# Grouping of the hidden-dimension blocks in the first feed-forward layer, over latent and context tokens

A Trainium2 kernel in Tile, reviewed for correctness before it was run.

## The reference

~~~python
import math
import jax, jax.numpy as jnp
from jax import lax
import numpy as np
D_MODEL = 1024
BATCH = 1
SEQ = 512
DEPTH = 2
GRID_W = 64
CTX_LEN = 256
N_MIXERS = 2
FF_HIDDEN = 2816
RW_HEAD = 64
RW_HEADS = D_MODEL // RW_HEAD
DECAY_LORA = 64
AAA_LORA = 64
GATE_LORA = 160
HY_N_FILT = 2
HY_BANDS = 16
HY_EMB = 2 * HY_BANDS + 1
HY_HID = 64
HY_FAST_DECAY = 0.3
HY_SLOW_DECAY = 1.5
HY_TARGET = 1e-2
NORM_EPS = 1e-6
GN_EPS = 64e-5
N_RWKV = (DEPTH + N_MIXERS - 1) // N_MIXERS
N_HYENA = DEPTH // N_MIXERS
kernel_name = 'hybrid_rwkv7_hyena_diffusion_block'
F32 = jnp.float32
def _rmsnorm(x, g):
    x32 = x.astype(F32)
    y = x32 * lax.rsqrt(jnp.mean(x32 * x32, axis=-1, keepdims=True) + NORM_EPS) * g.astype(F32)
    return y.astype(x.dtype)
def _pre(x, g, shift, scale):
    return _rmsnorm(x, g) * (1 + scale) + shift
def _swiglu(h, w_gu, w_down):
    gate, up = jnp.split(h @ w_gu, 2, axis=-1)
    return (jax.nn.silu(gate) * up) @ w_down
def _grid_shift(h):
    B, T, D = h.shape
    rows = T // GRID_W
    q = D // 4
    g = jnp.pad(h.reshape(B, rows, GRID_W, D), ((0, 0), (1, 1), (1, 1), (0, 0)))
    out = jnp.concatenate([g[:, 1:-1, :-2, :q], g[:, 1:-1, 2:, q:2 * q],
                           g[:, :-2, 1:-1, 2 * q:3 * q], g[:, 2:, 1:-1, 3 * q:]], axis=-1)
    return out.reshape(B, T, D)
def _seq_shift(h):
    q = h.shape[-1] // 4
    p = jnp.pad(h, ((0, 0), (1, 1), (0, 0)))
    prev, nxt = p[:, :-2], p[:, 2:]
    return jnp.concatenate([prev[..., :q], nxt[..., q:2 * q], prev[..., 2 * q:3 * q], nxt[..., 3 * q:]], axis=-1)
def _both(a):
    return jnp.stack([a, jnp.flip(a, axis=1)])
def _fb(a):
    return jnp.stack([a[0], jnp.flip(a[1], axis=1)])
def _wkv_scan(S0, w, k, v, kk, ka, r=None):
    tm = lambda a: jnp.moveaxis(a, 2, 0)
    xs = (tm(w), tm(k), tm(v), tm(kk), tm(ka)) + (() if r is None else (tm(r),))
    def step(S, inp):
        w_t, k_t, v_t, kk_t, ka_t = inp[:5]
        sa = jnp.einsum('dbhvk,dbhk->dbhv', S, kk_t)
        S = S * w_t[..., None, :] - sa[..., None] * ka_t[..., None, :] + v_t[..., None] * k_t[..., None, :]
        if r is None:
            return S, None
        return S, jnp.einsum('dbhvk,dbhk->dbhv', S, inp[5])
    S, y = lax.scan(step, S0, xs)
    return S, (None if y is None else jnp.moveaxis(y, 0, 2))
def _rwkv7_sequence(h, shifted, S0, p, with_out):
    (mix, w_rkv, w_o, w0, w1, w2, a0, a1, a2, g1, g2, k_k, k_a, r_k, ln_g, ln_b) = p
    B, T, D = h.shape
    heads = lambda a: a.reshape(a.shape[:-1] + (RW_HEADS, RW_HEAD)).astype(F32)
    xm = h[None] + (shifted - h)[None] * mix[:, None, None, :]
    xr, xw, xk, xv, xa, xg = xm
    k = xk @ w_rkv[1]
    vh = heads(xv @ w_rkv[2])
    w_pre = w0[:, None, None, :] + jnp.einsum('nbtr,nrd->nbtd', jnp.tanh(jnp.einsum('btd,ndr->nbtr', xw, w1)), w2)
    decay = jnp.exp(-jnp.exp(-jax.nn.softplus(-w_pre.astype(F32)) - 0.5))
    a = jax.nn.sigmoid((a0[:, None, None, :] + jnp.einsum('nbtr,nrd->nbtd', jnp.einsum('btd,ndr->nbtr', xa, a1), a2)).astype(F32))
    ah = heads(a)
    kk = heads(k * k_k)
    kk = kk / jnp.maximum(jnp.sqrt(jnp.sum(kk * kk, axis=-1, keepdims=True)), 1e-12)
    k_dir = heads(k)[None] * (1 + (ah - 1) * heads(k_a))
    ka = kk[None] * ah
    rh = heads(xr @ w_rkv[0]) if with_out else None
    S, y = _wkv_scan(S0, _fb(heads(decay)), _fb(k_dir), _both(vh), _both(kk), _fb(ka),
                     None if rh is None else _both(rh))
    if not with_out:
        return None, S
    y = y[0] + jnp.flip(y[1], axis=1)
    mu = jnp.mean(y, axis=-1, keepdims=True)
    var = jnp.mean(jnp.square(y - mu), axis=-1, keepdims=True)
    y = (y - mu) * lax.rsqrt(var + GN_EPS) * heads(ln_g) + heads(ln_b)
    k_bonus = 0.5 * (k_dir[0] + k_dir[1])
    y = y + jnp.sum(rh * k_bonus * r_k.astype(F32), axis=-1, keepdims=True) * vh
    g = jax.nn.sigmoid(xg @ g1) @ g2
    return (y.reshape(B, T, D).astype(h.dtype) * g) @ w_o, S
def _conv3(u, w, b):
    up = jnp.pad(u, ((0, 0), (1, 1), (0, 0)))
    return up[:, :-2] * w[0] + up[:, 1:-1] * w[1] + up[:, 2:] * w[2] + b
def _hyena_filters(L, f_w1, f_b1, f_freq, f_w2, f_b2, f_w3, deltas):
    f32 = lambda a: a.astype(F32)
    t = jnp.linspace(0.0, 1.0, L, dtype=F32)[:, None]
    ang = (2 * math.pi / L) * jnp.arange(L, dtype=F32)[:, None] * jnp.linspace(1e-4, HY_BANDS - 1, HY_BANDS, dtype=F32)[None]
    z = jnp.concatenate([t, jnp.cos(ang), -jnp.sin(ang)], axis=-1)
    hid = jnp.sin(f32(f_freq[0]) * (z @ f32(f_w1) + f32(f_b1)))
    hid = jnp.sin(f32(f_freq[1]) * (hid @ f32(f_w2) + f32(f_b2)))
    filt = (hid @ f32(f_w3)).reshape(L, HY_N_FILT, -1)
    return filt * jnp.exp(-t[:, :, None] * jnp.abs(f32(deltas)))
def _fftconv(u, filt, bias):
    L = u.shape[1]
    n = 2 * L
    y = jnp.fft.irfft(jnp.fft.rfft(u, n=n, axis=1) * jnp.fft.rfft(filt, n=n, axis=0)[None], n=n, axis=1)[:, :L]
    return y + u * bias.astype(F32)
def _hyena_sequence(h, p):
    (w_in, conv_w, conv_b, f_w1, f_b1, f_freq, f_w2, f_b2, f_w3, deltas, bias, w_out) = p
    L = h.shape[1]
    u = _conv3(h @ w_in, conv_w, conv_b).astype(F32)
    x1, x2, v = jnp.split(u, 3, axis=-1)
    filt = _hyena_filters(L, f_w1, f_b1, f_freq, f_w2, f_b2, f_w3, deltas)
    z = x1 * _fftconv(v, filt[:, 0], bias[0])
    z = x2 * _fftconv(z, filt[:, 1], bias[1])
    return z.astype(h.dtype) @ w_out
def setup_inputs(seed: int = 0) -> dict:
    key = jax.random.key(seed)
    ks = iter(jax.random.split(key, 64))
    nrm = lambda shape, s: jax.random.normal(next(ks), shape, F32) * s
    uni = lambda shape, lo, hi: jax.random.uniform(next(ks), shape, F32, lo, hi)
    D, F, NR, NH = D_MODEL, FF_HIDDEN, N_RWKV, N_HYENA
    max_decay = math.log(HY_TARGET) / HY_FAST_DECAY
    min_decay = math.log(HY_TARGET) / HY_SLOW_DECAY
    deltas = jnp.broadcast_to(jnp.linspace(min_decay, max_decay, D, dtype=F32), (NH, HY_N_FILT, D)) + nrm((NH, HY_N_FILT, D), 0.05)
    return {
        'x': nrm((BATCH, SEQ, D), 1.0),
        'c': nrm((BATCH, D), 1.0),
        'ctx': nrm((BATCH, CTX_LEN, D), 1.0),
        'c_ctx': nrm((D,), 1.0),
        'mod_w': nrm((DEPTH, D, 9 * D), 0.5 * D ** -0.5),
        'mod_b': nrm((DEPTH, 9 * D), 0.02),
        'norm_g': 1.0 + nrm((DEPTH, 3, D), 0.02),
        'ffn_w_gu': nrm((DEPTH, 2, D, 2 * F), D ** -0.5),
        'ffn_w_down': nrm((DEPTH, 2, F, D), F ** -0.5),
        'rw_mix': uni((NR, 6, D), 0.0, 1.0),
        'rw_w_rkv': nrm((NR, 3, D, D), D ** -0.5),
        'rw_w_o': nrm((NR, D, D), D ** -0.5),
        'rw_w0': uni((NR, 2, D), -6.5, -1.0),
        'rw_w1': nrm((NR, 2, D, DECAY_LORA), D ** -0.5),
        'rw_w2': nrm((NR, 2, DECAY_LORA, D), 0.5 * DECAY_LORA ** -0.5),
        'rw_a0': nrm((NR, 2, D), 0.1),
        'rw_a1': nrm((NR, 2, D, AAA_LORA), D ** -0.5),
        'rw_a2': nrm((NR, 2, AAA_LORA, D), 0.5 * AAA_LORA ** -0.5),
        'rw_g1': nrm((NR, D, GATE_LORA), D ** -0.5),
        'rw_g2': nrm((NR, GATE_LORA, D), GATE_LORA ** -0.5),
        'rw_k_k': 0.85 + nrm((NR, D), 0.02),
        'rw_k_a': 1.0 + nrm((NR, D), 0.02),
        'rw_r_k': nrm((NR, RW_HEADS, RW_HEAD), 0.1),
        'rw_ln_g': 1.0 + nrm((NR, D), 0.02),
        'rw_ln_b': nrm((NR, D), 0.02),
        'hy_w_in': nrm((NH, D, 3 * D), D ** -0.5),
        'hy_conv_w': nrm((NH, 3, 3 * D), 3 ** -0.5),
        'hy_conv_b': nrm((NH, 3 * D), 0.02),
        'hy_f_w1': nrm((NH, HY_EMB, HY_HID), HY_EMB ** -0.5),
        'hy_f_b1': nrm((NH, HY_HID), 0.1),
        'hy_f_freq': 1.0 + nrm((NH, 2, HY_HID), 0.02),
        'hy_f_w2': nrm((NH, HY_HID, HY_HID), HY_HID ** -0.5),
        'hy_f_b2': nrm((NH, HY_HID), 0.1),
        'hy_f_w3': nrm((NH, HY_HID, HY_N_FILT * D), 0.003),
        'hy_deltas': deltas,
        'hy_bias': nrm((NH, HY_N_FILT, D), 0.1),
        'hy_w_out': nrm((NH, D, D), D ** -0.5),
        'final_g': 1.0 + nrm((D,), 0.02),
    }
def reference(x, c, ctx, c_ctx, mod_w, mod_b, norm_g, ffn_w_gu, ffn_w_down,
              rw_mix, rw_w_rkv, rw_w_o, rw_w0, rw_w1, rw_w2, rw_a0, rw_a1, rw_a2, rw_g1, rw_g2,
              rw_k_k, rw_k_a, rw_r_k, rw_ln_g, rw_ln_b,
              hy_w_in, hy_conv_w, hy_conv_b, hy_f_w1, hy_f_b1, hy_f_freq, hy_f_w2, hy_f_b2, hy_f_w3,
              hy_deltas, hy_bias, hy_w_out, final_g):
    B = x.shape[0]
    rw = (rw_mix, rw_w_rkv, rw_w_o, rw_w0, rw_w1, rw_w2, rw_a0, rw_a1, rw_a2, rw_g1, rw_g2,
          rw_k_k, rw_k_a, rw_r_k, rw_ln_g, rw_ln_b)
    hy = (hy_w_in, hy_conv_w, hy_conv_b, hy_f_w1, hy_f_b1, hy_f_freq, hy_f_w2, hy_f_b2, hy_f_w3,
          hy_deltas, hy_bias, hy_w_out)
    last_rec = ((DEPTH - 1) // N_MIXERS) * N_MIXERS
    xl, xc = x, ctx
    for i in range(DEPTH):
        ctx_live, ctx_full = i <= last_rec, i < last_rec
        ml = [m[:, None, :] for m in jnp.split(jax.nn.silu(c) @ mod_w[i] + mod_b[i], 9, axis=-1)]
        mc = jnp.split(jax.nn.silu(c_ctx) @ mod_w[i] + mod_b[i], 9) if ctx_live else None
        xl = xl + 0.5 * ml[2] * _swiglu(_pre(xl, norm_g[i, 0], ml[0], ml[1]), ffn_w_gu[i, 0], ffn_w_down[i, 0])
        if ctx_live:
            xc = xc + 0.5 * mc[2] * _swiglu(_pre(xc, norm_g[i, 0], mc[0], mc[1]), ffn_w_gu[i, 0], ffn_w_down[i, 0])
        hl = _pre(xl, norm_g[i, 1], ml[3], ml[4])
        hc = _pre(xc, norm_g[i, 1], mc[3], mc[4]) if ctx_live else None
        j = i // N_MIXERS
        if i % N_MIXERS == 0:
            p = tuple(a[j] for a in rw)
            S0 = jnp.zeros((2, B, RW_HEADS, RW_HEAD, RW_HEAD), F32)
            yc, S_ctx = _rwkv7_sequence(hc, _seq_shift(hc), S0, p, ctx_full)
            yl, _ = _rwkv7_sequence(hl, _grid_shift(hl), S_ctx, p, True)
        else:
            p = tuple(a[j] for a in hy)
            yl = _hyena_sequence(hl, p)
            yc = _hyena_sequence(hc, p) if ctx_full else None
        xl = xl + ml[5] * yl
        if ctx_full:
            xc = xc + mc[5] * yc
            xc = xc + 0.5 * mc[8] * _swiglu(_pre(xc, norm_g[i, 2], mc[6], mc[7]), ffn_w_gu[i, 1], ffn_w_down[i, 1])
        xl = xl + 0.5 * ml[8] * _swiglu(_pre(xl, norm_g[i, 2], ml[6], ml[7]), ffn_w_gu[i, 1], ffn_w_down[i, 1])
    return _rmsnorm(xl, final_g)
_first_inputs = setup_inputs
def setup_inputs(seed=0):
    import zlib
    import numpy as np
    out = dict(_first_inputs(seed))
    spreads = {}
    factors = {'norm_g': 6.502,
     'rw_w1': 38.732,
     'rw_w2': 38.203,
     'rw_a0': 8.0,
     'rw_k_k': 200.0,
     'rw_k_a': 8.0,
     'rw_ln_g': 200.0,
     'rw_ln_b': 200.0,
     'hy_w_in': 5.912,
     'hy_conv_w': 6.42,
     'hy_conv_b': 200.0,
     'hy_f_w1': 8.0,
     'hy_f_b1': 8.0,
     'hy_f_freq': 8.0,
     'hy_f_w2': 7.179,
     'hy_f_b2': 8.0,
     'hy_f_w3': 7.433,
     'hy_deltas': 8.0,
     'hy_bias': 8.0,
     'hy_w_out': 6.175,
     'final_g': 19.947,
     'ctx': 8.0,
     'c_ctx': 8.0,
     'rw_w0': 4.526}
    for name, (base, spread) in spreads.items():
        noise = np.random.default_rng([zlib.crc32(name.encode()), seed]).standard_normal(out[name].shape)
        drawn = base * np.exp(spread * noise) if base else spread * noise
        out[name] = __import__('jax').numpy.asarray(drawn.astype(out[name].dtype))
    for name, factor in factors.items():
        out[name] = (out[name] * factor).astype(out[name].dtype)
    return out
_drawn_inputs = setup_inputs
def setup_inputs(seed=0):
    import zlib
    import numpy as np
    out = dict(_drawn_inputs(seed))
    spreads = {}
    factors = {'rw_k_k': 5.633, 'rw_ln_g': 3.742, 'rw_ln_b': 3.847, 'final_g': 2.704}
    for name, (base, spread) in spreads.items():
        noise = np.random.default_rng([zlib.crc32(name.encode()), seed]).standard_normal(out[name].shape)
        drawn = base * np.exp(spread * noise) if base else spread * noise
        out[name] = __import__('jax').numpy.asarray(drawn.astype(out[name].dtype))
    for name, factor in factors.items():
        out[name] = (out[name] * factor).astype(out[name].dtype)
    return out
~~~

## The kernel before

This version passed the check below.

Parts that the change does not touch are left out, as marked.

~~~python
import math
from contextlib import ExitStack
import numpy as np
import concourse.bass as bass
import concourse.tile as tile
from concourse import mybir
F32 = mybir.dt.float32
F32R = mybir.dt.float32r
I32 = mybir.dt.int32
AF = mybir.ActivationFunctionType
ALU = mybir.AluOpType
AX = mybir.AxisListType
PSUM = bass.MemoryType.PSUM
DRAM = bass.MemoryType.DRAM
P = 128
D = 1024
DT = D // P
F = 2816
FT = F // P
TL = 512
TC = 256
TA = TL + TC
NP = 4
RING = 10
RKT = 15
NG = 1
GEND = 36
LA = 11
LDA = 1
SVB = 5
KLB = 2
ET = mybir.EngineType
MS = {ET.PE, ET.DVE}
NPREP = 1.3
MXP = 2
MK = {ET.DVE, ET.Activation}
MKN = (2, 2, 2, 2, 0, 3, 3, 2)
MKO = 5
KW = 5
PQ = 3
WPOOL = True
PB = 2
BF16 = mybir.dt.bfloat16
NVEC = 2
NL = 0
ML = {ET.PE, ET.DVE, ET.Pool}
NZ = 4
NLD = 2
FIRST = {"AG", "KK", "Bc", "L", "Dl"}
NBG = (1, 1, 2)
READY = {39: (4, 5), 43: (3, 6), 47: (7,)}
ZB = 8
THIRD = (2, 3, 6, 7, 9, 10, 12, 13)
HFS = 2
GB = 3
HSK = 3
NI = ((3, 3, 3), (2, 2, 3), (3, 3, 3), (3, 3, 3))
IO, UQ, O1, O2 = 6, 3, 1, 0
NC = TA // 64
LAT = (0, TL, "l")
CTX = (TL, TC, "c")
HALVES = [(0, TL // 2, "l"), (TL // 2, TL // 2, "l")]
_PV = (
# ... lines 64 to 72 left out
PVI = {n: i * DT for i, n in enumerate(_PV)}
NPV = len(_PV) * DT
# ... lines 75 to 94 left out
CST = {}
# ... lines 96 to 124 left out
def hyena_constants():
    L = TL
# ... lines 127 to 137 left out
def host_arrays(I):
    I = {k: np.asarray(v) for k, v in I.items()}
    A = {}
# ... lines 141 to 170 left out
    A = {k: np.ascontiguousarray(a) for k, a in A.items()}
# ... lines 172 to 174 left out
class Norm:
# ... lines 176 to 178 left out
    def tile(self, tag, shape, h, bufs=1):
        return self.K.gnp.tile(shape, F32, tag=f"{tag}{h}", name=self.K.nm(tag), bufs=bufs)
    def sq(self, h, m):
# ... lines 182 to 184 left out
        if self.acc[h] is None:
            self.acc[h] = self.tile("nacc", [P, w], h)[:, :w]
            nc.scalar.activation(self.acc[h], src, AF.Square)
        else:
            q = self.tile("nsq", [P, max(w for _, w, _ in self.segs)], "", 2)[:, :w]
            nc.scalar.activation(q, src, AF.Square)
            nc.vector.tensor_add(self.acc[h], self.acc[h], q)
    def stat(self, h):
# ... lines 193 to 199 left out
        v, y, t = (self.tile(n, [P, nt], h) for n in ("nv", "ny", "nt"))
# ... lines 201 to 203 left out
    def bcast(self, h):
# ... lines 205 to 213 left out
        self.pb[h] = self.tile("nacc", [P, w], h)[:, :w]
# ... lines 215 to 221 left out
    def parts(self, pool, h, m, hi, lo):
# ... lines 223 to 225 left out
        t = pool.tile([P, 512], F32, tag="nx", name=self.K.nm("nx"))[:, :w]
# ... lines 227 to 233 left out
class K:
    def __init__(self, tc, A, ctx):
# ... lines 236 to 240 left out
        self.dram = ctx.enter_context(tc.tile_pool(name="scratch", bufs=1, space=DRAM))
        self.bg = []
        self.uid = 0
    def pool(self, name, bufs, ctx=None):
        return (ctx or self.ctx).enter_context(self.tc.tile_pool(name=name, bufs=bufs))
    def psum(self, cx, bufs=8):
        self.psp = cx.enter_context(self.tc.tile_pool(name="psum", bufs=bufs, space=PSUM))
# ... lines 248 to 258 left out
    def ps(self, w=512):
        return self.psp.tile([P, 512], F32, tag="ps", name=self.nm("ps"))[:, :w]
    def const(self, name, shape, dt=F32):
        return self.cp.tile(shape, dt, tag=name, name=name)
# ... lines 263 to 306 left out
    def mod_raw(self, src, held=None):
        raw = self.modp.tile([P, D], F32, tag="mraw", name=self.nm("mraw"), bufs=self.nmod)
# ... lines 309 to 312 left out
    def mod_pe(self, i, k, whos=("l", "c")):
# ... lines 314 to 323 left out
        row = self.modp.tile([2, D], F32, tag="mrow", name=self.nm("mrow"))
# ... lines 325 to 331 left out
    def mod_rows(self, whos):
        nc = self.nc
        self.rows = {}
        for w in whos:
            t = self.rows[w] = self.modp.tile([P, D], F32, tag=f"mc{w}", name=self.nm("mc"))
# ... lines 337 to 339 left out
    def mod_dve(self, i, k, whos):
        nc = self.nc
        cols = {w: self.modp.tile([P, DT], F32, tag=f"mcol{w}", name=self.nm("mcol")) for w in whos}
        for m in range(DT):
            o = k * D + m * P
            raw = self.mod_raw(self.A["mod_wt"][i, o : o + P], self.begun)
            for j, w in enumerate(whos):
                dst = raw
                if j < len(whos) - 1:
                    dst = self.modp.tile([P, D], F32, tag="mprod", name=self.nm("mprod"))
# ... lines 350 to 377 left out
    def wfetch(self, n):
        while self.wplan and len(self.wq) < n:
            src, k, cols, rows = self.wplan.pop(0)
            raw = self.rawp.tile([P, 2048], F32, tag="raw", name=self.nm("raw"))[:rows, : k * cols]
# ... lines 382 to 384 left out
    def wload(self):
# ... lines 386 to 388 left out
        for a in range(0, n, nk):
            b = min(nk, n - a)
            hi = self.splp.tile([P, 1024], F32R, tag="whi", name=self.nm("whi"))[:rows, : b * cols]
            lo = self.splp.tile([P, 1024], F32R, tag="wlo", name=self.nm("wlo"))[:rows, : b * cols]
# ... lines 393 to 407 left out
    def rsqrt(self, pool, v, shape, bufs=None, tags=("rsy", "rst")):
        nc = self.nc
        y = pool.tile(shape, F32, tag=tags[0], name=self.nm("rsy"), bufs=bufs)
        t = pool.tile(shape, F32, tag=tags[1], name=self.nm("rst"), bufs=bufs)
# ... lines 412 to 421 left out
    def tail(self, n, xh, xl, post, nxt, later=None, mid=None):
        W = {}
# ... lines 424 to 453 left out
    def head(self, pool, tp, nrm, W):
        hh, hl = ([pool.tile([P, W], F32R, tag=f"{n}{m}", name=self.nm(n)) for m in range(DT)] for n in ("hh", "hl"))
# ... lines 456 to 482 left out
    def ffn(self, X, segs, i, s, f, parts, nrm, nxt, first=None):
        nc, tc = self.nc, self.tc
        W = sum(w for _, w, _ in segs)
        with ExitStack() as cx:
            self.psum(cx)
            self.raw_pool(cx)
            hp = self.pool("ffh", 1, cx)
            np_ = self.pool("ffn", 2, cx)
            self.splp = self.pool("spl", 3 if first else 6, cx)
            if first:
                first()
            dp = self.pool("ffd", 1, cx)
            tp = self.pool("fft", 2, cx)
# ... lines 496 to 511 left out
            def glu(pg, pu, a, b, o, w):
                sg = tp.tile([P, 512], F32, tag="sg", name=self.nm("sg"))[:, :w]
# ... lines 514 to 518 left out
            for n in parts:
                dh, dl = [], []
                for jp in range(j0, j0 + n, 2):
                    wg = self.wload()
                    wu = self.wload()
                    ab = [
                        [dp.tile([P, W], F32R, tag="d" + x, name=self.nm("d" + x), bufs=nb) for x in "hl"] for _ in range(2)
# ... lines 526 to 545 left out
                    if jp == 0 and self.bg:
                        self.mod_rows(("l", "c") if first else ("l",))
                    self.bg_step(4 if first and j0 == 0 else 2)
                j0 += n
                if j0 == sum(parts):
# ... lines 551 to 566 left out
    def scratch(self, name, shape):
        return self.dram.tile(shape, F32, tag=name, name=name)
# ... lines 569 to 579 left out
    def head_rows(self, pool, tag, ri, n, nt, pad):
        nc = self.nc
        out = pool.tile([48, nt * P], F32R, tag=tag, name=self.nm(tag), bufs=1)
# ... lines 583 to 595 left out
    def rwkv_proj(self, X, nrm, xclose):
        nc = self.nc
        A = self.A
        for m in range(DT):
            nc.sync.dma_start(self.S_x[m], X[m][:, :TL])
        with ExitStack() as cx:
            self.psq = cx.enter_context(self.tc.tile_pool(name="psq", bufs=PQ, space=PSUM))
# ... lines 603 to 606 left out
            raw = self.rawp.tile([P, 2048], F32, tag="raw", name=self.nm("raw"))[:48, :D]
# ... lines 608 to 614 left out
            h = [hp.tile([P, TA], F32, tag=f"h{m}", name=self.nm("h")) for m in range(DT)]
            self.sps = lambda w: self.psq.tile([P, 512], F32, tag="pq", name=self.nm("pq"))[:, :w]
            omix = hp.tile([P, 6 * DT], F32, tag="omix", name="omix")
# ... lines 618 to 649 left out
            def mix(j, W, pool):
                for m in range(DT):
                    t = pool.tile([P, TA], F32, tag="xm", name=self.nm("xm"))[:, :W]
                    mix_part(t, j, m, True, W > TL)
                    yield m, t
            def mixed(j, W):
                xh, xl = [], []
                for m, t in mix(j, W, ep):
                    a = xp.tile([P, TA], F32R, tag="xh", name=self.nm("xh"))[:, :W]
                    b = xp.tile([P, TA], F32R, tag="xl", name=self.nm("xl"))[:, :W]
# ... lines 660 to 662 left out
                return xh, xl
            def prod(ncols, xh, xl, segs, first=None):
                for c0 in range(0, ncols, 256):
                    cn = min(256, ncols - c0)
                    wh, wl = self.wload()
                    ccs = [slice(c1, min(c1 + P, cn)) for c1 in range(0, cn, P)]
                    ptss = first(wh, wl, ccs) if first and c0 == 0 else None
                    for q, cc in enumerate(ccs):
                        if ptss:
# ... lines 672 to 680 left out
                        yield (c0 + cc.start) // P, pts
            both, lat = [LAT, CTX], [LAT]
            order = ExitStack()
            def first(wh, wl, ccs):
# ... lines 685 to 687 left out
                for q, (o, w, _) in enumerate(both):
# ... lines 689 to 691 left out
                    def mix_(m):
                        ts[m] = ep.tile([P, TA], F32, tag="ev", name=self.nm("xf"), bufs=3)
# ... lines 694 to 719 left out
            def evac(pts, segs, tag, func=AF.Copy, rows=P, scale=1.0):
                t = ep.tile([P, TA], F32, tag="ev", name=self.nm(tag), bufs=3)[:rows]
# ... lines 722 to 724 left out
            def lora(xs, func, stack):
# ... lines 726 to 734 left out
                lo = ep.tile([P, TA], F32, tag="ev", name=self.nm("llo"), bufs=3)
                t2 = ep.tile([P, TA], F32, tag="ev", name=self.nm("ll2"), bufs=3)
# ... lines 737 to 742 left out
            xh, xl = (
                [xp.tile([P, TA], F32R, tag="x" + n, name=self.nm("x" + n)) for _ in range(DT)] for n in "hl"
# ... lines 745 to 748 left out
            for m, pts in prod(D, xh, xl, both, first):
# ... lines 750 to 765 left out
                sq = ep.tile([P, TA], F32, tag="ev", name=self.nm("sq"), bufs=3)
# ... lines 767 to 771 left out
            kn = self.midp.tile([P, 3, 96], F32, tag="kn", name="kn")
# ... lines 773 to 778 left out
            pad = ep.tile([P, TA], F32, tag="ev", name=self.nm("pad"), bufs=3)
# ... lines 780 to 795 left out
            for m, pts in prod(D, xh, xl, both):
# ... lines 797 to 805 left out
                vt = ep.tile([P, TA], F32, tag="ev", name=self.nm("vt"), bufs=3)
# ... lines 807 to 825 left out
    def rwkv_prep(self, bp):
        nc = self.nc
        cE = 0.5 * math.exp(-0.5)
        W = TA // 2
# ... lines 830 to 832 left out
        def ps(w):
            return self.psq.tile([P, 512], F32, tag="pq", name=self.nm("pq"))[:, :w]
        def T(tag, w=W, bufs=2):
            return bp.tile([P, W], F32, tag=tag, name=self.nm(tag), bufs=bufs)[:, :w]
        def lora2(m):
            raw = bp.tile([P, 4, P], F32, tag="l2r", name=self.nm("l2r"), bufs=1)
            hi = bp.tile([P, 4, P], F32R, tag="l2h", name=self.nm("l2h"), bufs=1)
            lo = bp.tile([P, 4, P], F32R, tag="l2l", name=self.nm("l2l"), bufs=1)
# ... lines 841 to 845 left out
        def front(s):
# ... lines 847 to 863 left out
            for d in range(2):
                q = bp.tile([P, nch, 65], F32, tag=f"q{d}", name=self.nm("q"))
# ... lines 866 to 880 left out
        def middle(s):
# ... lines 882 to 888 left out
            for d in range(2):
# ... lines 890 to 897 left out
                Ep = bp.tile([P, nch, 65], F32, tag="Ep", name=self.nm("Ep"), bufs=1)
# ... lines 899 to 903 left out
                if d == 0:
                    EA, ER, EK = Em[:, :, 0:64], Em[:, :nl, 1:65], Ep[:, :, 1:65]
                else:
                    EA, ER, EK = Ep[:, :, 1:65], Ep[:, :nl, 0:64], Em[:, :, 0:64]
                AR = bp.tile([P, nch, 2, 64], F32, tag="AR", name=self.nm("AR"), bufs=2)
# ... lines 909 to 914 left out
                KD = bp.tile([P, nch, 2, 64], F32, tag="KD", name=self.nm("KD"), bufs=2)
# ... lines 916 to 928 left out
        def back(s):
            m, wl, o = s["m"], s["wl"], s["o"]
            pt = ps(wl)
            rks = bp.tile([P, P], F32, tag="rks", name=self.nm("rks"), bufs=1)
# ... lines 933 to 954 left out
    def rwkv_scan(self, cx, po):
# ... lines 956 to 958 left out
        ysum = po.tile([P, DT, TL], F32, tag="ysum", name="ysum")
        selg = po.tile([P, 256], F32, tag="selg", name="selg")
        def T(shape, tag, bufs=1):
            return pools[tag not in FIRST].tile(shape, F32, tag=tag, name=self.nm(tag), bufs=bufs)
# ... lines 963 to 974 left out
        M = len(lines[0])
        def load(i):
# ... lines 977 to 981 left out
            AG = T([P, 2, 2, NP, 2, 64], "AG", RING)
            KK = T([P, 2, NP, 2, 64], "KK", 2)
# ... lines 984 to 1013 left out
        def keys(t, g, ci):
# ... lines 1015 to 1018 left out
            KT = t.setdefault("KT", {})[g, ci] = T([P, NP, 2, 64], "KT", 2)
# ... lines 1020 to 1031 left out
        def stage_a(t, g, ci, lead):
# ... lines 1033 to 1045 left out
            else:
                sc = self.psc.tile([P, NP, 2, 2, 64], F32, tag="sc", name=self.nm("sc"))
# ... lines 1048 to 1067 left out
        def lanes2(t):
            L = T([P, 32, 32], "L", 2)
# ... lines 1070 to 1142 left out
        def off2(t):
            lrs, hrs, lc, hc = halves(t["d"])
            XTc = t["XT"].rearrange("p c a t -> p (c a) t")
            NX = t["NX"]
# ... lines 1147 to 1152 left out
        S = {}
        pss, psy = ([self.pst.tile([P, 2, NP, 64], F32, tag=f"{n}{d}", name=f"{n}{d}", bufs=1) for d in range(2)] for n in ("pss", "psy"))
        def carry(t, g, ci):
            d, ch = t["d"], t["chs"][ci]
            SV = t["v"][g, ci]
# ... lines 1158 to 1168 left out
        def rhs(t, g, ci):
# ... lines 1170 to 1174 left out
            R = t["R"] = T([P, NP, 64], f"RHS{t['d']}", 1)
# ... lines 1176 to 1181 left out
        def solve(t, g, ci):
            SV, R = t["v"][g, ci], t["R"]
# ... lines 1184 to 1215 left out
        def gate():
            rows = (P, 32)
            raw = lambda: po.tile([P, 512], F32, tag="gr", name=self.nm("gr"))
            part = lambda tag, bufs: po.tile([P, 512], F32R, tag=tag, name=self.nm("gh"), bufs=bufs)
# ... lines 1220 to 1229 left out
            for m in range(DT):
# ... lines 1231 to 1233 left out
                wh, wl = (po.tile([P, 2 * P], F32R, tag="g" + x, name=self.nm("gw")) for x in "hl")
# ... lines 1235 to 1253 left out
        def post(chs, wp, tg):
# ... lines 1255 to 1257 left out
            w = lambda tag, bufs=1: wp.tile([P, DT, 64], F32, tag=tag + tg, name=self.nm(tag), bufs=bufs)
            def loads(c):
# ... lines 1260 to 1264 left out
                return v, gt
            first = loads(cs[0])
            sqs = []
            for j, y in enumerate(ys):
# ... lines 1269 to 1297 left out
            for j, y in enumerate(ys):
                v, gt = first if j == 0 else loads(cs[j])
                pt = self.ps()
                for i in range(2):
# ... lines 1302 to 1330 left out
        N = len(blocks)
# ... lines 1332 to 1422 left out
    def rwkv_out(self, X, w, nxt, ysum, post):
        nc = self.nc
        with ExitStack() as cx:
# ... lines 1426 to 1430 left out
            yh, yl = ([yp.tile([P, TL], F32R, tag=f"y{n}{m}", name=f"y{n}{m}") for m in range(DT)] for n in "hl")
# ... lines 1432 to 1454 left out
    def rwkv(self, X, nrm, xclose, newX):
        nc = self.nc
        with ExitStack() as cx:
            self.rwkv_scratch()
            mp = self.midp = self.pool("mid", 1, cx)
            self.rk32 = mp.tile([P, DT], F32, tag="rk32", name="rk32")
            nc.vector.tensor_scalar(self.rk32, self.pv("r_k"), 32.0, None, ALU.mult)
            self.omka = mp.tile([P, DT], F32, tag="omka", name="omka")
            nc.vector.tensor_scalar(self.omka, self.pv("k_a"), -0.5, 1.0, ALU.mult, ALU.add)
            self.hka = mp.tile([P, DT], F32, tag="hka", name="hka")
            nc.vector.tensor_scalar(self.hka, self.pv("k_a"), 0.5, None, ALU.mult)
            self.hkk = mp.tile([P, DT], F32, tag="hkk", name="hkk")
            nc.vector.tensor_scalar(self.hkk, self.pv("k_k"), 0.5, None, ALU.mult)
            self.hw0 = mp.tile([P, 2, DT], F32, tag="hw0", name="hw0")
            self.ha0 = mp.tile([P, 2, DT], F32, tag="ha0", name="ha0")
# ... lines 1470 to 1472 left out
            self.PC = mp.tile([P, DT, 2, NC], F32, tag="PC", name="PC")
            with ExitStack() as c2:
                mp = self.midp = self.pool("mid2", 1, c2)
                self.midw, self.mida = (
                    [mp.tile([P, TA], F32R, tag=f"{n}{d}", name=f"{n}{d}") for d in range(2)] for n in ("mw", "ma")
                )
                self.selT = mp.tile([48, D], F32R, tag="selT", name="selT")
                self.rwkv_proj(X, nrm, xclose)
            po = self.pool("post", 1, cx)
            with ExitStack() as c2:
                self.pst = c2.enter_context(self.tc.tile_pool(name="pstate", bufs=1, space=PSUM))
                self.psc = c2.enter_context(self.tc.tile_pool(name="pscore", bufs=1, space=PSUM))
# ... lines 1485 to 1491 left out
            X = newX()
# ... lines 1493 to 1496 left out
    def hyena_filters(self, fd, sp, mkwp, ps):
        nc = self.nc
        A = self.A
        TWO_PI = 2 * math.pi
# ... lines 1501 to 1503 left out
        MAGIC = 1.5 * 2**23
        LIM = float(np.nextafter(np.float32(math.pi), np.float32(0)))
        def load(n, shape):
            t = sp.tile(shape, F32, tag=n, name=n)
# ... lines 1508 to 1511 left out
        delt = sp.tile([P, 2 * D], F32, tag="delt", name="delt")
        nc.sync.dma_start(delt, A["delt"].to_broadcast([P, 2 * D]))
        nc.scalar.activation(delt, delt, AF.Abs)
        def sine(pt, j, tag):
            t = sp.tile([65, TL], F32, tag=tag, name=tag)
            a = t[:64]
            k = sp.tile([64, TL], F32, tag="sink", name=self.nm("sink"))
# ... lines 1519 to 1538 left out
        for n in range(2):
            for hf in range(2):
                co = n * D + hf * 512
                fh, fl = [], []
                for tt in range(4):
                    pt = ps()
                    nc.tensor.matmul(pt, h2[:, tt * P : (tt + 1) * P], fw3[:, co : co + 512], start=True, stop=True)
                    e = wp.tile([P, 512], F32, tag="e", name=self.nm("e"), bufs=2)
                    nc.scalar.activation(e, delt[:, co : co + 512], AF.Exp, scale=negt[:, tt : tt + 1])
                    nc.vector.tensor_mul(e, e, pt)
                    a = wp.tile([P, 512], F32R, tag=f"fh{tt}", name=self.nm("fh"))
                    b = wp.tile([P, 512], F32R, tag=f"fl{tt}", name=self.nm("fl"))
# ... lines 1551 to 1553 left out
                    if tt % 2:
                        yield
                first = {}
                for bl in range(2):
                    S = [self.S_G[n][hf][q][:, 2 * bl : 2 * bl + 2] for q in range(2)]
                    for im in range(2):
                        eo = []
                        for k in range(2):
# ... lines 1562 to 1564 left out
                            if bl == 0:
                                x = wp.tile([P, 512], F32, tag=f"eo{im}{k}", name=self.nm("eo"))
                                nc.scalar.copy(x, pt)
                                first[im, k] = x
                            else:
                                x = wp.tile([P, 512], F32, tag="g", name=self.nm("g"), bufs=GB)
                                nc.vector.scalar_tensor_tensor(
                                    x, first[1 - im, k], self.c("sgn" if im else "nsg"), pt, ALU.mult, ALU.add
                                )
                            eo.append(x)
                        e, o = eo
                        g = wp.tile([P, 512], F32, tag="g", name=self.nm("g"), bufs=GB)
                        nc.gpsimd.tensor_tensor(g, e, o, ALU.add)
                        nc.sync.dma_start(S[0][:, im], g)
                        if bl == 0:
                            g = wp.tile([P, 512], F32, tag="g", name=self.nm("g"), bufs=GB)
# ... lines 1581 to 1588 left out
    def load_split(self, pool, name, src, n, cols):
        nc = self.nc
        raw = self.rawp.tile([P, 2048], F32, tag="raw", name=self.nm("raw"))[:, : n * cols].rearrange("p (a c) -> p a c", a=n)
        nc.sync.dma_start(raw, src.rearrange("(a p) c -> p a c", p=P))
        hi = pool.tile([P, n, cols], F32R, tag=name + "h", name=name + "h")
        lo = pool.tile([P, n, cols], F32R, tag=name + "l", name=name + "l")
        self.split(hi, lo, raw)
        return hi, lo
    def hyena(self, X, nrm, xclose, newX):
        nc = self.nc
        A = self.A
# ... lines 1600 to 1606 left out
        with ExitStack() as cx:
# ... lines 1608 to 1617 left out
            def pair(pool):
                return [pool.tile([P, 4, 512], F32R, tag="vt" + "hl"[j], name=self.nm("vt")) for j in range(2)]
# ... lines 1620 to 1629 left out
            with ExitStack() as c1:
                psq = c1.enter_context(self.tc.tile_pool(name="psf", bufs=4, space=PSUM))
# ... lines 1632 to 1634 left out
                filt = self.hyena_filters(
                    fd, sp, lambda: self.pool("hfw", 1, c1), lambda: psq.tile([P, 512], F32, tag="pf", name=self.nm("pf"))
                )
                next(filt)
                hh, hl, prods = self.head(hp, up, nrm, TL)
                def conv3(q, m, pt, pool=up, bufs=None):
                    u = pool.tile([P, TL], F32, tag="u", name=self.nm("u"), bufs=bufs)
                    cw = [self.pv(f"cw{j}{q}")[:, m : m + 1] for j in range(3)]
                    nc.scalar.activation(u, pt, AF.Identity, bias=self.pv(f"cb{q}")[:, m : m + 1], scale=cw[1])
                    nc.vector.scalar_tensor_tensor(u[:, 1:], pt[:, : TL - 1], cw[0], u[:, 1:], ALU.mult, ALU.add)
                    nc.vector.scalar_tensor_tensor(u[:, : TL - 1], pt[:, 1:], cw[2], u[:, : TL - 1], ALU.mult, ALU.add)
                    if q < 2:
                        nc.sync.dma_start(S_u[q * DT + m], u)
                    return u
                late = []
                for q in qs[:2]:
                    for mp in range(0, DT, 2):
                        wh, wl = self.wload()
                        cs = [slice(mm * P, (mm + 1) * P) for mm in range(2)]
                        pts = prods([(wh, wl, c) for c in cs], LAT, [0, 1]) if q == qs[0] and mp == 0 else None
                        if pts:
                            xclose()
                        for mm in range(2):
                            m = mp + mm
                            c = cs[mm]
                            if pts:
                                pt = pts[mm]
                            else:
                                pt = self.ps()
                                for k in range(DT):
                                    self.mm3(pt, wh[k][:, c], wl[k][:, c], hh[k], hl[k], k == 0, k == DT - 1)
                            if late:
                                token_major(*late.pop())
                            u = conv3(q, m, pt)
                            if q == 2:
                                if m % 4 == 0:
                                    vts[0, m // 4] = pair(vp)
                                late.append((m, u, vts[0, m // 4]))
                            for _ in range(HFS):
                                next(filt, None)
                for _ in filt:
                    pass
            self.psum(cx)
            c1 = cx.enter_context(ExitStack())
            zp = self.pool("yz", ZB, c1)
            gp = self.pool("yg", 1, c1)
            tp = self.pool("yt", 2, c1)
            def last():
                for mp in range(0, DT, 2):
                    wh, wl = self.wload()
                    for mm in range(2):
                        c = slice(mm * P, (mm + 1) * P)
                        pt = self.ps()
                        for k in range(DT):
                            self.mm3(pt, wh[k][:, c], wl[k][:, c], hh[k], hl[k], k == 0, k == DT - 1)
                        conv3(qs[2], mp + mm, pt, tp, 1)
                        yield
            def spectra(n, hf, vt, Z):
                for q in range(2):
                    G = gp.tile([P, 4, 512], F32, tag=f"G{q}", name=self.nm("G"))
                    nc.sync.dma_start(G, self.S_G[n][hf][q])
                    V = {}
                    for bl in range(2):
                        for im in range(2):
                            pt = self.ps()
                            ft = q + 2 * im
                            c = slice(ft * P, (ft + 1) * P)
                            for k in range(2):
                                self.mm3(pt, fd[0][:, k, c], fd[1][:, k, c], vt[0][:, 2 * bl + k], vt[1][:, 2 * bl + k],
                                         k == 0, k == 1)
                            V[bl, im] = pt
                    yield
                    terms = {
                        (0, 0): [((0, 0), 0, 1), ((0, 1), 1, -1)],
                        (0, 1): [((0, 1), 0, 1), ((0, 0), 1, 1)],
                        (1, 0): [((1, 0), 0, 1), ((1, 1), 1, -1), ((0, 0), 2, 1), ((0, 1), 3, -1)],
                        (1, 1): [((1, 1), 0, 1), ((1, 0), 1, 1), ((0, 1), 2, 1), ((0, 0), 3, 1)],
                    }
                    for (bl, im), ts in terms.items():
                        acc = tp.tile([P, 512], F32, tag="za", name=self.nm("za"))
                        for j, (vk, gk, sg) in enumerate(ts):
                            if j == 0:
                                nc.vector.tensor_mul(acc, V[vk], G[:, gk, :])
                            else:
                                t = tp.tile([P, 512], F32, tag="zt", name=self.nm("zt"))
                                nc.vector.tensor_mul(t, V[vk], G[:, gk, :])
                                nc.gpsimd.tensor_tensor(acc, acc, t, ALU.add if sg > 0 else ALU.subtract)
                        a = zp.tile([P, 512], F32R, tag="zh", name=self.nm("zh"))
                        b = zp.tile([P, 512], F32R, tag="zl", name=self.nm("zl"))
                        self.split(a, b, acc)
                        Z[q, bl, im] = (a, b)
                    yield
            def inverse(n, hf, Z, mm):
                pt = self.ps()
                c = slice(mm * P, (mm + 1) * P)
                for bl in range(2):
                    for j, (q, im) in enumerate([(0, 0), (1, 0), (0, 1), (1, 1)]):
                        zh, zl = Z[q, bl, im]
                        self.mm3(pt[:, bl * 256 : bl * 256 + 256], zh[:, c], zl[:, c], idf[0][:, j], idf[1][:, j],
                                 j == 0, j == 3)
                m = hf * 4 + mm
                z = tp.tile([P, TL], F32, tag="gx", name=self.nm("gx"))
                nc.sync.dma_start(z, S_u[n * DT + m])
                nc.vector.tensor_mul(z, z, pt)
                return m, z
            def conv(n, hf):
                Z = {}
                yield from spectra(n, hf, vts[n, hf], Z)
                out = vts[n + 1, hf] = pair(v2 if n == hf else vp)
                prev = None
                for mm in range(4):
                    m, z = inverse(n, hf, Z, mm)
                    if n == 0:
                        if prev:
                            token_major(*prev)
                        prev = (m, z, out)
                    else:
                        self.split(out[0][:, mm], out[1][:, mm], z)
                    if mm % 2:
                        yield
                if prev:
                    token_major(*prev)
            gens = [conv(n, hf) for n in range(2) for hf in range(2)]
            live, step = [], 0
            third = last()
            while gens or live:
                for _ in range(THIRD.count(step)):
                    next(third, None)
                if gens and step % HSK == 0:
                    live.append(gens.pop(0))
                step += 1
                live = [g for g in live if next(g, 0) is None]
            for _ in third:
                pass
            X = []
            nxt = Norm(self, X, 1, 2, HALVES)
            def post(m, pt, o, w, h):
                nc.vector.scalar_tensor_tensor(
                    X[m][:, o : o + w], pt, self.gate("l", 1, 1)[:, m : m + 1], X[m][:, o : o + w], ALU.mult, ALU.add
                )
            def later():
                c1.close()
                cy.close()
                self.splp = self.pool("spl2", 6, cx)
                X.extend(newX())
                for m in range(DT):
                    nc.sync.dma_start(X[m], self.S_x[m])
                self.open_norm()
            yh, yl = ([vts[2, k // 4][j][:, k % 4] for k in range(DT)] for j in range(2))
            self.tail(DT, yh, yl, post, nxt, later)
        return X, nxt
    def final(self, nrm, out):
        with ExitStack() as cx:
            self.psum(cx)
            tp = self.pool("fn", 4, cx)
            for h, (o, w, _) in enumerate(nrm.segs):
                nrm.stat(h)
                nrm.bcast(h)
                for m in range(0, DT, 2):
                    t = tp.tile([P, 2, w], F32, tag="ft", name=self.nm("ft"))
                    for j in range(2):
                        nrm.scaled(h, m + j, t[:, j], self.pv("fg"))
                    self.nc.sync.dma_start(out[m * P : (m + 2) * P, o : o + w].rearrange("(a p) t -> p a t", p=P), t)
def build(tc, A, out):
    with ExitStack() as ctx:
        nc = tc.nc
        k = K(tc, A, ctx)
        k.consts()
        xs = ExitStack()
        xp = xs.enter_context(tc.tile_pool(name="x0", bufs=1, side="right"))
        X = [xp.tile([P, TA], F32, tag=f"x{m}", name=f"x0{m}") for m in range(DT)]
        box = {"st": xs}
        def open_norm():
            k.gnp = box["st"].enter_context(tc.tile_pool(name="norm", bufs=1, side="right"))
        k.open_norm = open_norm
        open_norm()
        k.nmod = 16
        both = ("l", "c")
        lat = ("l",)
        n0 = Norm(k, X, 0, 0, [LAT, CTX])
        n1 = Norm(k, X, 0, 1, [LAT, CTX])
        def first():
            with ExitStack() as cx:
                k.modp = k.pool("m0", 1, cx)
                cx.enter_context(tc.manual_schedule(engines={ET.PE}))
                for _ in k.mod_pe(0, 1):
                    pass
                for m in range(DT):
                    nc.sync.dma_start(X[m][:, :TL], A["xT"][m * P : (m + 1) * P])
                    nc.sync.dma_start(X[m][:, TL:], A["ctxT"][m * P : (m + 1) * P])
                for h in range(2):
                    for m in range(DT):
                        n0.sq(h, m)
                mod = k.mod_pe(0, 0)
                for skip, step, h in ((2, n0.stat, 0), (1, n0.stat, 1), (1, n0.bcast, 0), (1, n0.bcast, 1)):
                    for _ in range(skip):
                        next(mod)
                    step(h)
                for _ in mod:
                    pass
            k.nmod = 2
        k.bg_mods([(0, 2, both), (0, 3, both), (0, 4, both), (0, 5, lat), (0, 6, lat), (0, 7, lat), (0, 8, lat)])
        k.ffn(X, [LAT, CTX], 0, 0, 0, [4, 4, 4, 4, 2, 4], n0, n1, first)
        def new_x(tag):
            st = ExitStack()
            p = st.enter_context(tc.tile_pool(name=tag, bufs=1, side="right"))
            return st, lambda: [p.tile([P, TL], F32, tag=f"x{m}", name=f"{tag}{m}") for m in range(DT)]
        def open_x(tag):
            st, mk = new_x(tag)
            box["st"] = st
            return mk()
        X, nrm = k.rwkv(X, n1, xs.close, lambda: open_x("x1"))
        k.bg_mods([(1, j, lat) for j in range(5)])
        nxt = Norm(k, X, 1, 0, HALVES)
        k.ffn(X, [LAT], 0, 2, 1, [8, 6, 8], nrm, nxt)
        k.bg_mods([(1, j, lat) for j in range(5, 9)])
        nrm, nxt = nxt, Norm(k, X, 1, 1, HALVES)
        k.ffn(X, [LAT], 1, 0, 2, [8, 6, 8], nrm, nxt)
        X, nrm = k.hyena(X, nxt, box["st"].close, lambda: open_x("x2"))
        nxt = Norm(k, X, None, None, HALVES)
        k.ffn(X, [LAT], 1, 2, 3, [8, 6, 8], nrm, nxt)
        k.final(nxt, out)
        box["st"].close()
_OUT = (D, TL)
def kernel(**inputs):
    import concourse.bacc as _bacc
    from concourse.bass_utils import run_bass_kernel_spmd as _run
    arrays = host_arrays(inputs)
    nc = _bacc.Bacc("TRN2", target_bir_lowering=False, num_devices=1)
    args = {n: nc.dram_tensor(f"in_{n}", a.shape, F32, kind="ExternalInput").ap() for n, a in arrays.items()}
    out = nc.dram_tensor("out_0", _OUT, F32, kind="ExternalOutput").ap()
    with tile.TileContext(nc, schedule_with_timeline_sim=True) as tc:
        build(tc, args, out)
    r = _run(nc, [{f"in_{n}": a for n, a in arrays.items()}], core_ids=[0])
    return np.ascontiguousarray(r.results[0]["out_0"].T)[None]
~~~

## The change

The first feed-forward layer covers 768 tokens and walks its 22 hidden blocks in groups. Each group runs gate and up products, then a down product that accumulates into `X`. The change merges the closing groups of 2 and 4 into one group of 6, so one whole down pass with its PSUM evacuations disappears. The closing pass, which also feeds the next norm's statistics, gets longer accumulation chains behind which that norm work can hide.

~~~diff
--- before.py
+++ after.py
@@ -1833,9 +1833,9 @@
                 for _ in mod:
                     pass
             k.nmod = 2
         k.bg_mods([(0, 2, both), (0, 3, both), (0, 4, both), (0, 5, lat), (0, 6, lat), (0, 7, lat), (0, 8, lat)])
-        k.ffn(X, [LAT, CTX], 0, 0, 0, [4, 4, 4, 4, 2, 4], n0, n1, first)
+        k.ffn(X, [LAT, CTX], 0, 0, 0, [4, 4, 4, 4, 6], n0, n1, first)
         def new_x(tag):
             st = ExitStack()
             p = st.enter_context(tc.tile_pool(name=tag, bufs=1, side="right"))
             return st, lambda: [p.tile([P, TL], F32, tag=f"x{m}", name=f"{tag}{m}") for m in range(DT)]
~~~

## The check

The check is the build for the chip, then a run in the instruction-level simulator with its race detector on. The run must end, and the outputs must be finite and agree with the reference within bounds. The ways it can end:

A. it passes
B. a data race: two accesses to the same memory (SBUF, PSUM or DRAM) that nothing orders, a PSUM bank conflict among them
C. a semaphore race: a wait that different increments can meet, or an increment or clear that is not ordered with a wait and can change what the wait sees
D. deadlock or hang: instructions wait on each other for ever, whether the build finds the cycle, the simulator stops, or the run times out
E. NaN or inf turns up in an output or on the way
F. wrong values: finite, but they differ from the reference by more than the check allows
G. a read of memory that was never written or still holds another tile's data, or an access out of bounds
H. the build refuses the kernel: no space, an operand or instruction that the hardware rules do not allow, or a check of the builder such as low-precision accumulation
I. the chip stops the program with an error

## The review, before the run

**Coverage.** `[4, 4, 4, 4, 6]` sums to 22 = `FT`, as before. The test `if j0 == sum(parts):` still fires once, after the last group. `range(j0, j0 + n, 2)` gives 2+2+2+2+3 = 11 trips, the same as 2+2+2+2+1+2. The `bg_step` call in that loop therefore runs 11 times with unchanged arguments, because `j0 == 0` covers the same two trips. The background modulation work likely does not fall short.

**Shapes.** A down weight of 6 blocks by 256 columns takes 1536 of the 2048 columns in `raw`. `wload` cuts it into pieces that fit `[P, 1024]`, 4 blocks and then 2. The later layers already use a group of 6 in `[8, 6, 8]`, so `min(nk, n - a)` handles the remainder. The weight plan is in left-out lines; it has to follow `parts`, as it already does for differing lists.

**Numerics.** The same 22 products are summed, and one intermediate addition into `X` becomes PSUM accumulation. One chain grows to 6 blocks of three matmuls in a 512-column fp32 bank. Later layers run chains of 8, so the difference is only rounding.

**SBUF space, first doubt.** A `dh`/`dl` pair costs 2 × 768 × 4 = 6 KiB per partition. If `nb` follows `max(parts)`, the pool grows by 12 KiB. The Trainium skill's SBUF page gives about 208 KiB usable.
- Rough sum in this phase: `X` 24, norm about 7, `hh`/`hl` 48, `nx` 4, split weights 24, modulation about 20, `sg` 4 to 8, constants about 8, and 8 per raw buffer.
- With three raw buffers and 24 for `d`, that is about 188 to 192 KiB, or about 200 to 204 after the change.
- During `first()`, `nmod = 16` puts 64 KiB of `mraw` plus a 4 KiB row where `dp` later opens. That region is reused after the inner stack closes, so 36 KiB for `d` plausibly fits.
- If `nb` is `max(parts)` plus spare slots, the pool may not fit. If `nb` is a constant below 6, the group holds more live tiles than slots and the build finds a deadlock.

**Split-weight ring, second doubt.** `self.pool("spl", 3 if first else 6, cx)` gives this layer three `whi` and three `wlo` slots. A down load of 4 blocks took one slot of each; a load of 6 takes two.
- In an ordinary down pass this only reduces overlap. The tiles are consumed in order, and the fourth tile waits for the first.
- `tail` keeps its weights in `W = {}`, which suggests a load is used for one segment and kept for the other.
- Two kept loads need four slots against three. Without manual PE order, PE can start the second load's banks on its first piece, run the other segment of the first load, and so free a slot.
- With three kept loads, or with manual PE order, that escape closes: a later bank's first write waits on a weight slot that only a still later bank can free.
- The older closing group of 4 gave three loads in three slots. The later layers give three loads in six slots with 8 blocks. The new setting breaks that ratio.

**PSUM.** The pool has 8 one-bank slots. The number of accumulators per output block does not change, only chain length. Each bank is evacuated through dependencies the framework tracks.

**Races and uninitialised reads.** No manual semaphore or unmanaged buffer is added. Slot reuse is ordered by tile releases. Every `d` tile in the group is written by `glu` before the down product reads it.

**Least trust.** The three-slot `spl` ring inside `tail` with six blocks deserves the least, followed by `nb` and the 12 KiB. Both depend on left-out lines. The merged group uses a size that works elsewhere and appears to fit, and the ring can probably drain through reordering, so passing is narrowly the likeliest single outcome.

A 41%, B 1%, C 1%, D 27%, E 0%, F 1%, G 1%, H 28%, I 0%.

Forecast: A.

## The result

The version deadlocked.

~~~text
DeadlockException: Deadlock detected!
Tile raw_664_4972 (needed by I-4973, InstDMACopy from kernel.py::383) is waiting for a slot of tag 'raw' of pool 'raw' (bufs=2); all of that tag's slots are held by raw_633_4926, raw_634_4929.
Tile whi_600_4551 (needed by I-4553, InstTensorCopy from kernel.py::406) is waiting for a slot of tag 'whi' of pool 'spl' (bufs=3); all of that tag's slots are held by whi_589_4491, whi_591_4495, whi_598_4547.
If the tiles on a line above must be live at the same time, raise bufs= for their tag or give some of them another tag.
  line 1866, in kernel: with tile.TileContext(nc, schedule_with_timeline_sim=True) as tc:
~~~

## Why

**The lines.** `[4, 4, 4, 4, 6]` puts six blocks in the closing group. `self.pool("spl", 3 if first else 6, cx)` still gives this layer three `whi` and three `wlo` slots. A split piece holds 1024 columns, because `wload` allocates `[P, 1024]`. A down load of 4 blocks by 256 columns is 1024, so one piece. A load of 6 is 1536, so two pieces.

**Reading the message.** The names carry two rising numbers. `whi_600_4551` is needed by I-4553, so tiles and instructions seem to share the second counter: hi tile, lo tile, then the copy.
- `whi_589_4491` and `whi_591_4495` are four apart, which fits two back-to-back pieces of one load.
- `whi_598_4547` and `whi_600_4551` fit the two pieces of the next load.
- In code order the waiter `whi_600` comes after all three holders. It is the second piece of the second load. The holders are both pieces of the first load and the first piece of the second.

So two loads live together need four slots, and there are three.

**Why the first load is still held.** Between the loads lie counters 4499 to 4546, 48 numbers, and names 593 to 597, five. The lines that used them are left out; one reading fits both counts:
- Two accumulators of 6 blocks × 3 matmuls, each with its `ps` tile, make 38.
- Two evacuations, each followed by the `nsq` tile, square and add of `Norm.sq`, make 8.
- One `raw` tile and its DMA make 2. The total is 48 numbers and five names.

Four such chains, which two output columns over both segments would need, already take 72 matmuls and cannot fit. On this reading the first load had served two of its four chains, most likely those of only one of `LAT` and `CTX`. Its matmuls for the other segment come later in code, after the second load. That agrees with `tail` keeping weights in `W = {}`, and the `nsq` work in this count would place the loads in that closing pass.

**The cycle.** The first piece of the second load is held for chains that also need its second piece. That piece waits for a slot. The first load's slots come free only after its other segment's matmuls, which stand later in code and did not run ahead.

**The `raw` line** is most likely a consequence. `raw_633` and `raw_634` come later in code than `whi_600`. The split at I-4553 still has to read its own raw tile, which is not among the two holders. They therefore appear to belong to a later pool also named `raw`, whose consumers are stuck behind the same point.

**Before the change** the closing group was 4 blocks: one piece per load, so the kept loads fitted in the three slots. That version passed. The later layers close with 8 blocks, two pieces per load, in six slots.

**Repair.** No repaired run is shown. The supported one is a closing group of four blocks; the earlier list is the form that ran and passed. Moving the 6 away from the end, as in `[4, 4, 4, 6, 4]`, would also take the two-piece loads out of the closing pass (not run). Raising the 3 to 4 covers the two loads counted here (not run). It costs 8 KiB per partition, and the evidence does not show whether that fits or whether a third load is kept.

Nothing in the message points to the `bg_mods` lines or the block total.

**Not settled:** the body of `tail`, how many loads `W` keeps, whether PE order was fixed there or something else kept the later matmuls back, and whether the larger group's `d` tiles fit in SBUF.

## On a chip

No program for the chip came out, since the builder stopped while assigning slots. Nothing shown says what such a program would do on silicon. The cycle is a real shortage of slots for the given order of work, not a false alarm over a harmless access; this rests on the tool message and the code.

## The review in hindsight

The review found the cause and forecast another letter. It wrote "Two kept loads need four slots against three", which is the reading the tool's `whi` line supports, and gave D 27%.

It then talked itself out with "PE can start the second load's banks on its first piece, run the other segment of the first load, and so free a slot." That needs matmuls placed later in the code to be issued ahead of a stalled chain. The review assumed the reordering would happen without a line that secures it. It called the condition open ("Without manual PE order"), named three kept loads as a case in which the escape closes, which the message does not rule out, and still counted the doubt as probably closed.

The printed code leaned the other way. `manual_schedule(engines={ET.PE})` shows that this kernel fixes PE order in places, and `MS = {ET.PE, ET.DVE}`, whose use is left out, hints at more of them. The other closing passes whose split pool is printed, with two pieces per load, have six slots: `3 if first else 6`, and `spl2` with 6. The review noted that "The new setting breaks that ratio" but let a hoped-for reordering outweigh it. The order inside `tail` is in left-out lines, so certainty was not available.

H at 28% rested on SBUF space, which the message does not mention.

## What to carry to other kernels

When a group size changes, recount how many ring tiles one load takes: crossing a piece boundary, here 1024 columns, doubles the demand on the ring at once. Multiply by the number of loads kept alive together and compare with `bufs`, separately for each call that sets its own `bufs`. If the count exceeds the slots, do not rely on later matmuls being moved ahead to free one before checking that nothing holds them back, such as manual PE order, or a later bank's first write that waits on a weight slot that only a still later bank can free.
